# A change to a kernel

A Trainium2 kernel in Tile for eight cores. Each change is traced through the code before it is run; then its result is given, and at the end why.

## The inputs

From the reference program:

~~~python
D_MODEL = 1024
BATCH = 1
SEQ = 256
DEPTH = 2
N_A_LAYERS = DEPTH // 2
N_B_LAYERS = DEPTH - N_A_LAYERS
HGRN_EXPAND = 128
HGRN_HEADS = D_MODEL // HGRN_EXPAND
HGRN_DK = HGRN_EXPAND
HGRN_DV = D_MODEL // HGRN_HEADS
HGRN_D_KEY = HGRN_HEADS * HGRN_DK
HGRN_D_VAL = HGRN_HEADS * HGRN_DV
HGRN_CHUNK = 64
NSA_HEADS = 16
NSA_KV_HEADS = 4
NSA_GROUP = NSA_HEADS // NSA_KV_HEADS
NSA_HEAD_DIM = D_MODEL // NSA_HEADS
NSA_Q_WIDTH = NSA_HEADS * NSA_HEAD_DIM
N_BRANCH = 3
CMP_BLOCK = 32
CMP_STRIDE = 16
CMP_HIDDEN = 256
SEL_BLOCK = 64
N_SELECT = 16
WINDOW = 512
Q_BLOCK = 128
ROPE_THETA = 10000.0
FFN_HIDDEN = -(-8 * D_MODEL // (3 * 256)) * 256
EPS = 1e-6
NEG_INF = -1e30
FORCE_SCORE = 1e9
kernel_name = 'yoco_hgrn2_nsa_hybrid'
_drawn_inputs = setup_float32
def setup_float32(seed: int = 0) -> dict:
    key = jax.random.key(0)
    ks = jax.random.split(key, 24)
    D = D_MODEL
    def nrm(k, shape, scale):
        return jax.random.normal(k, shape, jnp.float32) * scale
    def gain(k, shape):
        return 1.0 + nrm(k, shape, 0.02)
    return {
        'x': nrm(ks[0], (BATCH, SEQ, D), 1.0),
        'c': nrm(ks[1], (BATCH, D), 1.0),
        'ada_w': nrm(ks[2], (2 * DEPTH, D, 3 * D), 0.5 * D ** -0.5),
        'ada_b': nrm(ks[3], (2 * DEPTH, 3 * D), 0.02),
        'norm_mix': gain(ks[4], (DEPTH, D)),
        'norm_ffn': gain(ks[5], (DEPTH, D)),
        'hgrn_w_in': nrm(ks[6], (N_A_LAYERS, D, 2 * HGRN_D_KEY + 2 * HGRN_D_VAL), D ** -0.5),
        'hgrn_lower_bounds': nrm(ks[7], (N_A_LAYERS, HGRN_D_KEY), 0.5),
        'hgrn_out_norm': gain(ks[8], (N_A_LAYERS, HGRN_DV)),
        'hgrn_w_out': nrm(ks[9], (N_A_LAYERS, HGRN_D_VAL, D), HGRN_D_VAL ** -0.5),
        'kv_ada_w': nrm(ks[10], (D, 2 * D), 0.5 * D ** -0.5),
        'kv_ada_b': nrm(ks[11], (2 * D,), 0.02),
        'kv_norm': gain(ks[12], (D,)),
        'nsa_w_kv': nrm(ks[13], (D, 2 * N_BRANCH * NSA_KV_HEADS * NSA_HEAD_DIM), D ** -0.5),
        'nsa_k_norm': gain(ks[14], (N_BRANCH, NSA_HEAD_DIM)),
        'cmp_pos': nrm(ks[15], (2, CMP_BLOCK, NSA_HEAD_DIM), 0.1),
        'cmp_w1': nrm(ks[16], (2, CMP_BLOCK * NSA_HEAD_DIM, CMP_HIDDEN), (CMP_BLOCK * NSA_HEAD_DIM) ** -0.5),
        'cmp_w2': nrm(ks[17], (2, CMP_HIDDEN, NSA_HEAD_DIM), CMP_HIDDEN ** -0.5),
        'nsa_w_q': nrm(ks[18], (N_B_LAYERS, D, NSA_Q_WIDTH + N_BRANCH * NSA_HEADS), D ** -0.5),
        'nsa_q_norm': gain(ks[19], (N_B_LAYERS, NSA_HEAD_DIM)),
        'nsa_w_out': nrm(ks[20], (N_B_LAYERS, NSA_Q_WIDTH, D), NSA_Q_WIDTH ** -0.5),
        'ffn_w_in': nrm(ks[21], (DEPTH, D, 2 * FFN_HIDDEN), D ** -0.5),
        'ffn_w_out': nrm(ks[22], (DEPTH, FFN_HIDDEN, D), FFN_HIDDEN ** -0.5),
    }
def setup_float32(seed=0):
    import zlib
    import numpy as np
    out = dict(_drawn_inputs(seed))
    spreads = {}
    factors = {'norm_mix': 8.0,
     'norm_ffn': 6.905,
     'hgrn_out_norm': 8.0,
     'kv_ada_b': 8.0,
     'kv_norm': 24.347,
     'nsa_k_norm': 23.483,
     'cmp_pos': 26.454,
     'nsa_q_norm': 23.612}
    for name, (base, spread) in spreads.items():
        noise = np.random.default_rng([zlib.crc32(name.encode()), seed]).standard_normal(out[name].shape)
        drawn = base * np.exp(spread * noise) if base else spread * noise
        out[name] = __import__('jax').numpy.asarray(drawn.astype(out[name].dtype))
    for name, factor in factors.items():
        out[name] = (out[name] * factor).astype(out[name].dtype)
    return out
def setup_inputs():
    return {k: jnp.asarray(v).astype(jnp.bfloat16) for k, v in setup_float32(0).items()}
~~~

## The kernel

This version passes the check below. Parts that the changes do not touch are left out, as marked.

~~~python
import numpy as np
from concourse import mybir
import concourse.bass as bass
F32 = mybir.dt.float32
F16 = mybir.dt.float16
BF = mybir.dt.bfloat16
AF = mybir.ActivationFunctionType
OP = mybir.AluOpType
AX = mybir.AxisListType
G8 = [list(range(8))]
EPS = 1e-6
NEG = -1e30
LE, SI = "natural_log_exp_and_others", "silu_and_others"
def input_shard_spec():
    c = ("core_a", "core_b", "hbm")
    return {
        "c": (None, c),
        "ada_w": (None, c, None),
        "kv_ada_w": (c, None),
        "hgrn_w_out": (None, None, c),
        "nsa_w_out": (None, None, c),
        "ffn_w_out": (None, c, None),
    }
# ... lines 24 to 49 left out
def kernel(tc, ins, outs):
    nc = tc.nc
    E_ = mybir.EngineType
    tabs = [nc.inline_tensor(a, name=f"tab{i}") for i, a in enumerate(host_tables())]
    with tc.sbuf_pool(name="w", bufs=1) as wp, tc.sbuf_pool(name="s", bufs=1) as sp, tc.psum_pool(name="ps", bufs=1) as pp:
        with tc.manual_schedule(engines={E_.PE, E_.Activation, E_.DVE, E_.Pool, E_.SP}):
# ... lines 56 to 59 left out
            dst = {n: sp.tile(shp, dt, name=n) for n, shp, dt in spec}
            with tc.collective(replica_groups=G8, shared_outs=[d[:] for d in dst.values()], sems=len(dst)) as cc:
                body(tc, nc, ins, outs, tabs, wp, sp, pp, cc, dst, dict(zip(dst, cc.sems)))
def body(tc, nc, ins, outs, tabs, wp, sp, pp, cc, dst, sems):
    V, S, PE, PO, SY = nc.vector, nc.scalar, nc.tensor, nc.gpsimd, nc.sync
    out = outs[0]
    def sb(shape, dt, name, tag=None):
        return sp.tile(shape, dt, name=name, tag=tag or name)
    def bank(i, shape, dt=F32):
        return pp.tile(shape, dt, name=f"bank{i}", tag=f"b{i}")
    def load(dst, src, after=None, eng=SY):
        i = eng.dma_start(out=dst, in_=src)
        if after is not None:
            tc.add_manual_dep(i.ins, after.ins.name, mybir.DependencyInfo(mybir.DependencyClass.Sync, mybir.DependencyReason.DATA), reason="load order")
        return i
# ... lines 75 to 77 left out
    ada2 = [wp.tile([128, 2, 3072], BF, name=f"ada{i}", tag=f"ada{i}") for i in range(2)]
    ada = [ada2[l // 2][:, l % 2] for l in range(4)]
# ... lines 80 to 86 left out
    pid = SY.partition_id()
# ... lines 88 to 91 left out
    hw = wp.tile([128, 8, 4, 128], BF, name="hw", tag="hw")
    hsrc = ins["hgrn_w_in"][0].rearrange("(k p) (q h c) -> p k q h c", p=128, q=4, h=8)
    def load_hw(q, k0, k1, after=None):
        load(hw[:, k0:k1, q], hsrc[:, k0:k1, q, bass.ds(pid, 1), :].rearrange("p k h c -> p k (h c)"), after=after)
    load_hw(1, 0, 4)
# ... lines 97 to 106 left out
    A = sb([128, 3, 128], F16, "A")
# ... lines 108 to 112 left out
    vcz = sb([64, 128], F16, "vcz")
# ... lines 114 to 120 left out
    junk = [bank(7, [128, 512])]
    def W(n):
        for _ in range(n):
            PE.matmul(junk[0][:], wsrc[:, 0:128], wsrc[:], start=True, stop=True)
    def allgather(name, src, pat="R p f -> S p R f"):
        d = dst[name]
        n = cc.remote_dma_broadcast_einops(d[:], src[:], remote_sem=sems[name], repeat=pat)
        cc.wait_inc(sems[name], n, acquire=[d[:]])
        return d
    def gather2(name, src):
        return [allgather(name + "ab"[h], src[h]) for h in range(2)]
    def alltoall(name, src):
        d = dst[name]
        n = cc.remote_dma_broadcast_einops(d[:], src[:], remote_sem=sems[name], rearrange="R p S f -> S p R f")
        cc.wait_inc(sems[name], n, acquire=[d[:]])
        return d
# ... lines 137 to 146 left out
    vpid = V.partition_id()
    ppid = PO.partition_id()
    id16 = sb([128, 128], F16, "id16")
    def modpart(bk, cols):
        ps = bank(bk, [128, len(cols), 2])
        for i, (w, j) in enumerate(cols):
            PE.matmul(ps[:, i], w[:, j * 128:(j + 1) * 128], chl[:], start=True, stop=True)
        return ps
    ps0 = modpart(0, [(ada[0], j) for j in range(16)])
    mp0 = sb([128, 16], F32, "mp0")
    i_mp0 = V.tensor_reduce(mp0[:], ps0[:], axis=AX.X, op=OP.add)
    mr0 = allgather("mr0", mp0)
    PO.tensor_copy(id16[:], idb[:])
    W(3)
    load_hw(1, 4, 8, i_mp0)
    for q in (0, 2, 3):
        load_hw(q, 0, 8)
    wkv = wp.tile([128, 8, 6, 64], BF, name="wkv")
    ksrc = ins["nsa_w_kv"].rearrange("(k p) (j h c) -> p k j h c", p=128, j=6, h=4)
    wq = wp.tile([128, 8, 128], BF, name="wq")
    wg48 = wp.tile([128, 8, 48], BF, name="wg48")
    def load_wkv(lo, hi, after=None):
        for s_, j in list(enumerate((2, 4, 0, 1, 3, 5)))[lo:hi]:
            load(wkv[:, :, s_], ksrc[:, :, j, bass.ds(pid // 2, 1), :].rearrange("p k h c -> p k (h c)"), after=after)
            after = None
    cw2 = wp.tile([128, 2, 2, 64], BF, name="cw2")
    hgain = sb([128, 1], BF, "hgain")
    load(hgain[:], ins["hgrn_out_norm"].rearrange("o p -> p o"))
    tb = sb([128, 384 + 64 + 256], BF, "tb")
    load(tb[:], tabs[1][:])
    t_lm = tb[:, 0:384]
    t_cm = tb[:, 384:448]
    t_tri2 = tb[:, 448:704].rearrange("p (a b) -> p a b", a=2)
    load(ada[0][:, 2048:3072], ins["ada_w"][0][:, 2048:3072])
    load(ada[1], ins["ada_w"][1])
    hwo = wp.tile([128, 8, 128], BF, name="hwo")
    load(hwo[:], ins["hgrn_w_out"][0].rearrange("(k p) c -> p k c", p=128))
    fwi, fwo = [], []
    fsrc = ins["ffn_w_in"].rearrange("l (k p) (t h m) -> l p k t h m", p=128, t=2, h=8)
    def load_fwi(l):
        wi = wp.tile([128, 8, 2, 352], BF, name=f"fwi{l}", tag="fwi0")
        for t in range(2):
            load(wi[:, :, t], fsrc[l][:, :, t, bass.ds(pid, 1), :].rearrange("p k h m -> p k (h m)"))
        fwi.append(wi)
    def load_fwo(l, after=None):
        wo = wp.tile([128, 3, 1024], BF, name=f"fwo{l}", tag="fwo0")
        load(wo[:, 0:2], ins["ffn_w_out"][l, 0:256].rearrange("(m p) d -> p m d", p=128), after=after)
        load(wo[0:96, 2], ins["ffn_w_out"][l, 256:352])
        fwo.append(wo)
    load_fwi(0)
    ss0 = sb([128, 2, 2], F32, "ss0")
    r0 = sb([128, 2], F32, "r0")
    sqj = sb([128, 2, 1024], BF, "sqj", "F4")
    xo = sb([128, 2, 128], BF, "xo")
    dgx = sb([128, 2, 128], F16, "dgx")
    for j in range(2):
# ... lines 203 to 205 left out
    S.activation(r0[:], ss0[:, 0], AF.Ln, scale=1.0 / 1024, bias=eps[:])
    S.activation(r0[:], r0[:], AF.Exp, scale=-0.5)
    for j in range(2):
        V.tensor_scalar(dgx[:, j], idb[:], r0[:, j:j + 1], None, OP.mult)
    V.tensor_copy(xo[:], xt[:].rearrange("p j (h c) -> p j h c", h=8)[:, :, bass.ds(vpid, 1), :].rearrange("p j h c -> p j (h c)"))
    psv = bank(6, [128, 256], BF)
    PE.transpose(psv[:, 0:128], vec1[:], idb[:])
    vT = sb([128, 192], F32, "vT")
    V.tensor_copy(vT[:, 0:128], psv[:, 0:128])
    W(3)
    psx = [bank(1 + i, [128, 2, 256]) for i in range(4)]
# ... lines 217 to 224 left out
    m0 = sb([128, 16], F32, "m0")
    V.tensor_reduce(m0[:], mr0[:].rearrange("p r c -> p c r"), axis=AX.X, op=OP.add)
    V.tensor_tensor(m0[:], m0[:], vT[:, 0:16], OP.add)
    gs0 = sb([128, 8], F32, "gs0")
    V.scalar_tensor_tensor(gs0[:], m0[:, 8:16], 1.0, vT[:, 96:104], OP.add, OP.mult)
    hT = sb([128, 8, 256], F16, "hT", "C4")
    for k in range(8):
# ... lines 232 to 236 left out
    def proj(bk, q):
        ps = bank(bk, [128, 256])
        for k in (0, 2, 1, 3, 4, 6, 5, 7):
            PE.matmul(ps[:], hw[:, k, q], hT[:, k], start=(k == 0), stop=(k == 7))
        return ps
# ... lines 242 to 258 left out
    N = Nx[:, 1:257]
    V.tensor_tensor_scan(N, ones2[:], spf[:], 0.0, OP.mult, OP.add)
    S.activation(cq[:], cq[:], AF.Exp, scale=-1.0)
    P = sb([128, 256], F32, "P")
# ... lines 263 to 267 left out
    X = sb([128, 8, 256], F16, "X", "D4")
    Dl = sb([128, 6, 256], F32, "Dl", "G6")
    spz = sb([128, 256], F32, "spz")
    def levels(eng, lo, hi):
        for l in range(lo, hi):
            b = (32, 16, 8, 4, 2, 1)[l]
            n = 128 // b
            gv = N.rearrange("p (n t b) -> p n t b", t=2, b=b)
            pv = P[:].rearrange("p (n t b) -> p n t b", t=2, b=b)
            dv = Dl[:, l].rearrange("p (n t b) -> p n t b", t=2, b=b)
            gm = gv[:, :, 0, b - 1:b].to_broadcast([128, n, b])
            eng.tensor_tensor(dv[:, :, 0], pv[:, :, 0], gm, OP.subtract)
            eng.tensor_tensor(dv[:, :, 1], gm, gv[:, :, 1], OP.subtract)
    def times_q(lo, hi):
        for l in range(lo, hi):
            b = 128 >> l
            xv = X[:, l].rearrange("p (n t b) -> p n t b", t=2, b=b)[:, :, 1]
            V.tensor_tensor(xv, xv, qb[:].rearrange("p (n t b) -> p n t b", t=2, b=b)[:, :, 1], OP.mult)
# ... lines 286 to 327 left out
    Ds = sb([128, 2, 32], F16, "Ds")
    S.activation(cg[:], cg[:], AF.Exp)
    S.activation(cg[:], cg[:], AF.Ln, bias=1.0)
    with nc.allow_low_precision("sum of disjoint masked terms"):
        V.tensor_reduce(Ds[:].rearrange("p j t -> p (j t)"), Dm[:].rearrange("p l t -> p t l"), axis=AX.X, op=OP.add)
    for i in range(4):
        eng = V.tensor_copy if i % 2 else S.copy
        eng(A[32 * i:32 * i + 32, 0::2, 32 * i:32 * i + 32], Ds[32 * i:32 * i + 32])
    mp1 = sb([128, 32], F32, "mp1")
    i_mp1 = V.tensor_reduce(mp1[:], psm1[:], axis=AX.X, op=OP.add)
    mr1 = allgather("mr1", mp1)
    load_wkv(0, 1, i_mp1)
    S.activation(cg[:], cg[:], AF.Exp, scale=-1.0)
    gain32 = sb([128, 1], F32, "gain32")
    V.tensor_copy(gain32[:], hgain[:])
# ... lines 343 to 354 left out
    psr = [bank((4, 6)[h], [128, 128]) for h in range(2)]
    for h in range(2):
        S.activation(sqo[:, tk[h]], pso[:, tk[h]], AF.Square)
        PE.matmul(psr[h][:], onesb, sqo[:, tk[h]], start=True, stop=True)
    V.tensor_tensor(og[:], pso[:], sgg[:], OP.mult)
    for h in range(2):
        S.activation(rbo[:, tk[h]], psr[h][:], AF.Ln, scale=1.0 / 128, bias=eps[:])
        S.activation(rbo[:, tk[h]], rbo[:, tk[h]], AF.Exp, scale=-0.5)
        i_oT = V.tensor_tensor(oT[h][:], og[:, tk[h]], rbo[:, tk[h]], OP.mult)
    oG = gather2("oG", oT)
    W(6)
    load_wkv(1, 2, i_oT)
    md = sb([128, 112], F32, "md")
    V.tensor_reduce(md[:, 16:48], mr1[:].rearrange("p r c -> p c r"), axis=AX.X, op=OP.add)
    V.tensor_tensor(md[:, 16:48], md[:, 16:48], vT[:, 16:48], OP.add)
    gates = sb([128, 4], F32, "gates")
    V.tensor_copy(gates[:, 0:1], md[:, bass.ds(vpid + 16, 1)])
    gsc = sb([128, 4, 8], F32, "gsc")
    shc = sb([128, 4, 8], F16, "shc")
    def scale_shift(i, sc, sh, gn):
        V.scalar_tensor_tensor(gsc[:, i], md[:, sc:sc + 8], 1.0, vT[:, gn:gn + 8], OP.add, OP.mult)
        V.tensor_copy(shc[:, i], md[:, sh:sh + 8])
    V.tensor_copy(gates[:, 1:2], md[:, bass.ds(vpid + 40, 1)])
    scale_shift(0, 32, 24, 112)
    def ffn_scaled(l, i, plan):
        if plan[0] is None:
            fws.append(wp.tile([128, 8, 704], F16, name=f"fws{l}", tag="ada0"))
        for k, eng in plan[1:]:
            src = fwi[l][:, k].rearrange("p t m -> p (t m)")
            if eng is S:
                S.activation(fws[l][:, k], src, AF.Copy, scale=gsc[:, i, k:k + 1])
            else:
                eng.tensor_scalar(fws[l][:, k], src, gsc[:, i, k:k + 1], None, OP.mult)
    fws = []
    ffn_scaled(0, 0, [None, (0, S), (1, V), (2, V), (3, V)])
    xh = [[sb([128, 128], F16, f"xh{i}{h}") for h in range(2)] for i in range(3)]
    toks = [slice(0, 128), slice(128, 256)]
    def new_x(ps, gi, xi, fill=None, between=None):
        gt = gates[:, gi:gi + 1]
        xg = []
        for h in range(2):
            if h == 1 and between is not None:
                between()
            V.scalar_tensor_tensor(xh[xi][h][:], ps[h][:], gt, xT[:, toks[h]] if xi == 0 else xh[xi - 1][h][:], OP.mult, OP.add)
            xg.append(allgather(f"xG{xi}" + "ab"[h], xh[xi][h]))
        sqh = sb([128, 256], BF, f"sqh{xi}", "sqh")
        pss = bank(6, [128, 2])
# ... lines 402 to 407 left out
        ssp = sb([128, 2], F32, f"ssp{xi}")
        i_s = S.copy(ssp[:], pss[:])
        st = allgather(f"st{xi}", ssp)
        if fill is not None:
            fill(1)
        return xg, st, (i_s if xi == 2 else i_)
    def rms(st, xi):
        r = sb([128, 2], F32, f"rx{xi}")
        V.tensor_reduce(r[:], st[:].rearrange("p r c -> p c r"), axis=AX.X, op=OP.add)
        S.activation(r[:], r[:], AF.Ln, scale=1.0 / 1024, bias=eps[:])
        S.activation(r[:], r[:], AF.Exp, scale=-0.5)
        return r
    def outproj(w, src, gi, xi, fill=None):
        ps = [bank((0, 1)[h], [128, 128]) for h in range(2)]
        for h in range(2):
            for k in range(8):
                PE.matmul(ps[h][:], w[:, k], src[h][:, k], start=(k == 0), stop=(k == 7))
        return new_x(ps, gi, xi, fill)
    bps = {}
    def ffn_bias(l, i, ms):
        if l not in bps:
            bps[l] = bank(2, [128, 3, 2, 64])
        for m in ms:
            M = 128 if m < 2 else 96
            for t in range(2):
                for k in range(8):
                    PE.matmul(bps[l][0:M, m, t], fwi[l][:, k, t, m * 128:m * 128 + M], shc[:, i, k:k + 1].to_broadcast([128, 64]), start=(k == 0), stop=(k == 7))
        if 2 not in ms:
            return None
        bc = sb([128, 3, 2], F32, f"bc{l}")
        S.copy(bc[:, 0:2], bps[l][:, 0:2, :, 0])
        S.copy(bc[0:96, 2], bps[l][0:96, 2, :, 0])
        return bc
    bc0 = []
    def fill0(part):
        if part == 0:
            ffn_scaled(0, 0, [1, (4, V), (5, V), (6, V), (7, V)])
            ffn_bias(0, 0, (0, 1))
            bc0.append(ffn_bias(0, 0, (2,)))
    xg0, st0, i_x1 = outproj(hwo, oG, 0, 0, fill0)
    tf = sb([128, 194], F32, "tf")
    t_cos = tf[:, 0:64].rearrange("p (j d) -> p j d", j=2)
    t_sin = tf[:, 64:128].rearrange("p (j d) -> p j d", j=2)
    t_nsin = tf[:, 128:192].rearrange("p (j d) -> p j d", j=2)
    t_valid = tf[:, 192:194]
    gk = sb([128, 3, 64], BF, "gk")
    gq = sb([128, 64], BF, "gq")
    vec2 = sb([56, 128], BF, "vec2")
    load(vec2[0:16], ins["kv_ada_b"].rearrange("(j p) -> j p", p=128), after=i_x1)
    load_fwo(0)
    load(vec2[16:24], ins["kv_norm"].rearrange("(j p) -> j p", p=128))
    load(vec2[24:56], ins["cmp_pos"].rearrange("v (j l) d -> (v j) (l d)", l=2))
    load(tf[:], tabs[2][:])
    load(gk[:], ins["nsa_k_norm"].rearrange("(o b) d -> o b d", o=1).to_broadcast([128, 3, 64]))
    load(gq[:], ins["nsa_q_norm"][:].to_broadcast([128, 64]))
    load(ada2[1][:, 0, 0:2048], ins["ada_w"][2][:, 0:2048])
    kvada = wp.tile([128, 2048], BF, name="kvada")
    load(kvada[:], ins["kv_ada_w"][:])
    load(wq[:], ins["nsa_w_q"][0].rearrange("(k p) c -> p k c", p=128)[:, :, bass.ds(pid * 128, 128)])
    load_wkv(2, 4)
    def ffn(l, xg, st, i, bc, mid):
        r = rms(st, 2 * l)
        S.preload_act_table_set(SI)
        dg = sb([128, 2, 128], F16, f"dg{l}")
        for h in range(2):
            V.tensor_scalar(dg[:, h], idb[:], r[:, h:h + 1], None, OP.mult)
        prb = bank(6, [128, 256])
        rb = sb([128, 256], F32, f"rb{l}", "rb")
        u = [sb([128, 3, 128], F16, f"u{l}{h}", f"u{h}") for h in range(2)]
        pab = {}
        for h in range(2):
            for m in range(3):
                M = 128 if m < 2 else 96
                ps = bank(3 * h + m, [128, 2, 128])
                for t in range(2):
                    for k in range(8):
                        PE.matmul(ps[0:M, t], fws[l][:, k, t * 352 + m * 128:t * 352 + m * 128 + M], xg[h][:, k], start=(k == 0), stop=(k == 7))
                pab[h, m] = ps
                if h == 0 and m == 2:
                    PE.matmul(prb[:], onesb, dg[:].rearrange("p a b -> p (a b)"), start=True, stop=True)
                    S.copy(rb[:], prb[:])
        for h in range(2):
            def last(m, M):
                V.scalar_tensor_tensor(u[h][0:M, m], t2s[m][0:M], bc[0:M, m, 1:2], t1s[m][0:M], OP.add, OP.mult)
            t1s, t2s = [], []
            for m in range(3):
                M = 128 if m < 2 else 96
                t1 = sb([128, 128], F32, f"t1_{l}{h}{m}", f"t1_{h}{m}")
                t2 = sb([128, 128], F32, f"t2_{l}{h}{m}", f"t2_{h}{m}")
                t1s.append(t1)
                t2s.append(t2)
                V.tensor_tensor(t1[0:M], pab[h, m][0:M, 0], rb[0:M, toks[h]], OP.mult)
                S.activation(t1[0:M], t1[0:M], AF.Silu, bias=bc[0:M, m, 0:1])
                V.tensor_tensor(t2[0:M], pab[h, m][0:M, 1], rb[0:M, toks[h]], OP.mult)
                if m:
                    last(m - 1, 128)
            last(2, 96)
            if h == 0 and mid is not None:
                mid()
        rcv = []
        for h in range(2):
            pay = sb([128, 8, 128], F16, f"pay{l}{h}", f"F{h}")
            pss = [bank(b_, [128, 4, 128]) for b_ in ((0, 1), (2, 3))[h]]
            for g in range(2):
                for c in range(4):
                    for m in range(2):
                        PE.matmul(pss[g][:, c], fwo[l][:, m, (4 * g + c) * 128:(4 * g + c + 1) * 128], u[h][:, m], start=(c == 0 and m == 0), stop=False)
            for g in range(2):
                for c in range(4):
                    PE.matmul(pss[g][:, c], fwo[l][0:96, 2, (4 * g + c) * 128:(4 * g + c + 1) * 128], u[h][0:96, 2], start=False, stop=(c == 3))
                eng = V.tensor_copy if g else S.copy
                i_ = eng(pay[:, 4 * g:4 * g + 4], pss[g][:])
            if h == 0 and l == 0:
                load_wkv(4, 5, i_)
            rcv.append(alltoall(f"rcv{l}" + "ab"[h], pay))
        return rcv
# ... lines 524 to 532 left out
    gkq = sb([16, 64], F32, "gkq")
    PO.tensor_tensor(gkq[:], gk[0:16, 0], gq[0:16], OP.mult)
    def mid0():
        psv3 = bank(6, [128, 64], BF)
        PE.transpose(psv3[:, 0:56], vec2[:], idb[0:56, 0:56])
        S.copy(vT[:, 128:184], psv3[:, 0:56])
        for a in range(2):
            PO.tensor_copy(vb[:, a], vT[:, (48, 128)[a]:(48, 128)[a] + 16])
            PO.tensor_copy(vg[:, a], vT[:, (104, 144)[a]:(104, 144)[a] + 8])
        PO.tensor_copy(posb[:].rearrange("p a b -> p (a b)"), vT[:, 152:184])
    vb = sb([128, 2, 16], F32, "vb")
    vg = sb([128, 2, 8], F32, "vg")
    posb = sb([128, 2, 16], F16, "posb")
    rcv = ffn(0, xg0, st0, 0, bc0[0], mid0)
    ps = modpart(6, [(ada[2], j) for j in range(16)] + [(kvada[:], j) for j in range(16)])
    W(1)
    S.preload_act_table_set(LE)
    mp2 = sb([128, 32], F32, "mp2")
    i_mp2 = V.tensor_reduce(mp2[:], ps[:], axis=AX.X, op=OP.add)
    mr2 = allgather("mr2", mp2)
    load(wg48[:], ins["nsa_w_q"][0].rearrange("(k p) c -> p k c", p=128)[:, :, 1024:1072], after=i_mp2)
    for a in range(2):
        PO.tensor_copy(KKl[:].rearrange("p v (n s) -> p v n s", s=16)[:, :, 17 * a, 0::2], posb[:, :, 8 * a:8 * a + 8])
    wS = wp.tile([128, 8, 512], F16, name="wS", tag="hw")
    wgS = wp.tile([128, 8, 6], F16, name="wgS")
# ... lines 558 to 563 left out
    md2 = sb([128, 2, 16], F32, "md2")
    xg, st1, i_x2 = new_x(ps2, 1, 1, None, lambda: V.tensor_reduce(md2[:].rearrange("p a b -> p (a b)"), mr2[:].rearrange("p r c -> p c r"), axis=AX.X, op=OP.add))
    V.tensor_tensor(md2[:], md2[:], vb[:], OP.add)
    V.scalar_tensor_tensor(gsc[:, 1:3], md2[:, :, 8:16], 1.0, vg[:], OP.add, OP.mult)
    V.tensor_copy(shc[:, 1:3], md2[:, :, 0:8])
    cw1 = wp.tile([128, 2, 16, 256], BF, name="cw1")
    load_wkv(5, 6, i_x2)
    after = None
    for v in range(2):
        load(cw1[:, v], ins["cmp_w1"][v].rearrange("(j p) h -> p j h", p=128), after=after)
        after = None
    for v in range(2):
        load(cw2[:, v], ins["cmp_w2"][v].rearrange("(a p) d -> p a d", p=128))
    nwo = wp.tile([128, 8, 128], BF, name="nwo")
    load(ada2[1][:, 0, 2048:3072], ins["ada_w"][2][:, 2048:3072])
    load(ada2[1][:, 1], ins["ada_w"][3])
    load(nwo[:], ins["nsa_w_out"][0].rearrange("(k p) c -> p k c", p=128))
    load_fwi(1)
    brow = sb([128, 518], F32, "brow")
    for k in range(8):
        if k in (2, 5):
            S.activation(wS[:, k, 0:128], wq[:, k], AF.Copy, scale=gsc[:, 1, k:k + 1])
            S.activation(wS[:, k, 128:256], wkv[:, k, 0:2].rearrange("p a b -> p (a b)"), AF.Copy, scale=gsc[:, 2, k:k + 1])
        else:
            eng = PO if k == 7 else V
            eng.tensor_scalar(wS[:, k, 0:128], wq[:, k], gsc[:, 1, k:k + 1], None, OP.mult)
            eng.tensor_scalar(wS[:, k, 128:256], wkv[:, k, 0:2].rearrange("p a b -> p (a b)"), gsc[:, 2, k:k + 1], None, OP.mult)
    wg = wp.tile([128, 8, 3, 2], BF, name="wg")
    for br in range(3):
        PO.tensor_copy(wg[:, :, br], wg48[:].rearrange("p k (b h) -> p k b h", b=3)[:, :, br, bass.ds(ppid * 2, 2)])
    PO.tensor_tensor(wgS[:], wg[:].rearrange("p k a b -> p k (a b)"), gsc[:, 1].unsqueeze(2).to_broadcast([128, 8, 6]), OP.mult)
    PO.tensor_scalar(wS[:, 7, 256:384], wkv[:, 7, 2:4].rearrange("p a b -> p (a b)"), gsc[:, 2, 7:8], None, OP.mult)
    for k in range(8):
        PO.tensor_scalar(wS[:, k, 384:512], wkv[:, k, 4:6].rearrange("p a b -> p (a b)"), gsc[:, 2, k:k + 1], None, OP.mult)
    psb = bank(1, [128, 256])
    def bias_mm(o, i, w):
        for k in range(8):
            PE.matmul(o, shc[:, i, k:k + 1].to_broadcast([128, 128]), w(k), start=(k == 0), stop=(k == 7))
    bias_mm(psb[:, 0:128], 1, lambda k: wq[:, k])
    bias_mm(psb[:, 128:256], 2, lambda k: wkv[:, k, 0:2].rearrange("p a b -> p (a b)"))
    S.copy(brow[:, 0:256], psb[:])
    pst = [bank((4, 2)[j], [128, 256]) for j in range(2)]
    r1 = rms(st1, 1)
# ... lines 607 to 617 left out
    PT = sb([128, 2, 4, 64], F16, "PT", "G6")
    KV = sb([128, 2, 2, 64], F16, "KV")
# ... lines 620 to 630 left out
    def pt_qk(j):
        V.scalar_tensor_tensor(f2(PT[:, j]), pst[j][:, 0:256], r1[:, j:j + 1], brow[:, 0:256], OP.mult, OP.add)
        S.activation(f2(sqk[:, j]), f2(PT[:, j]), AF.Square)
    psB = bank(6, [128, 3, 134])
    pvv = []
    def proj_b():
        bias_mm(psB[:, 2, 0:128], 2, lambda k: wkv[:, k, 2:4].rearrange("p a b -> p (a b)"))
        bias_mm(psB[:, 2, 128:134], 1, lambda k: wg[:, k].rearrange("p a b -> p (a b)"))
        for j in range(2):
            for k in range(8):
                PE.matmul(psB[:, j, 0:128], xg[j][:, k], wS[:, k, 256:384], start=(k == 0), stop=(k == 7))
            for k in range(8):
                PE.matmul(psB[:, j, 128:134], xg[j][:, k], wgS[:, k], start=(k == 0), stop=(k == 7))
    def pt_kv():
        for j in range(2):
            V.scalar_tensor_tensor(f2(KV[:, j]), psB[:, j, 0:128], r1[:, j:j + 1], brow[:, 256:384], OP.mult, OP.add)
    def pt_g():
        for j in range(2):
            V.scalar_tensor_tensor(gl[:, j], psB[:, j, 128:134], r1[:, j:j + 1], brow[:, 384:390], OP.mult, OP.add)
        PO.tensor_scalar(ge[:].rearrange("p j b h -> p j (b h)"), gl[:], -1.0, 40.0, OP.mult, OP.min)
    def proj_v(part):
        if part == 2:
            pvv.append(bank(5, [128, 3, 128]))
            bias_mm(pvv[0][:, 2], 2, lambda k: wkv[:, k, 4:6].rearrange("p a b -> p (a b)"))
        else:
            for k in range(8):
                PE.matmul(pvv[0][:, part], xg[part][:, k], wS[:, k, 384:512], start=(k == 0), stop=(k == 7))
    def pt_vw():
        ps = pvv[0]
        for j in range(2):
            V.scalar_tensor_tensor(f2(vw[:, j]), ps[:, j], r1[:, j:j + 1], brow[:, 390:518], OP.mult, OP.add)
    def red(j):
        V.tensor_reduce(rn[:, j], sqk[:, j], axis=AX.X, op=OP.add)
    def ln_exp(j):
        S.activation(rn[:, j], rn[:, j], AF.Ln, scale=1.0 / 64, bias=eps[:])
        S.activation(rn16[:, j], rn[:, j], AF.Exp, scale=-0.5)
    def p_n(j):
        V.tensor_tensor(pn[:, j], PT[:, j], rn16[:, j].unsqueeze(2).to_broadcast([128, 4, 64]), OP.mult)
    def rope(j):
        V.tensor_tensor(ra[:, j], pn[:, j], rc[:, j], OP.mult)
        V.tensor_tensor(rbb[:, j, :, 0:32], pn[:, j, :, 32:64], rs[:, j, :, 0:32], OP.mult)
        V.tensor_tensor(rbb[:, j, :, 32:64], pn[:, j, :, 0:32], rs[:, j, :, 32:64], OP.mult)
        V.tensor_tensor(qr[:, j], ra[:, j, 0:2], rbb[:, j, 0:2], OP.add)
        dup = lambda a: a.unsqueeze(2).to_broadcast([128, 2, 2, 64])
        V.tensor_tensor(kr[:, j], dup(ra[:, j, 2:4]), dup(rbb[:, j, 2:4]), OP.add)
    ptc = [bank((3, 4)[v], [128, 256], F16) for v in range(2)]
    ptr = [bank(1, [128, 4, 128], F16)]
    qkT = [sb([128, 4, 128], F16, f"qkT{j}") for j in range(2)]
    def tr_c(j):
        for v in range(2):
            for l in range(2):
                PE.transpose(ptc[v][64 * l:64 * l + 64, j * 128:(j + 1) * 128], KV[:, j, v], id16[:])
    def tr_qk(j):
        if j:
            ptr.append(bank(6, [128, 4, 128], F16))
        PE.transpose(ptr[j][:, 3], f2(pn[:, j, 0:2]), id16[:])
        PE.transpose(ptr[j][:, 0], f2(qr[:, j]), id16[:])
        for b in range(2):
            PE.transpose(ptr[j][:, 1 + b], kr[:, j, b].rearrange("p a b -> p (a b)"), id16[:])
    mx = sb([128, 2, 2, 2], F32, "mx")
    nmx = sb([128, 2, 2, 2], F32, "nmx")
    den = sb([128, 2, 2, 2], F32, "den")
    p0 = sb([128, 2, 2, 128], F16, "p0")
    p1 = sb([128, 2, 2, 256], F16, "p1")
    psS = {}
    def scores(j, hs_=(0, 1)):
        n = 128 * (j + 1)
        for h in hs_:
            ps = bank((0, 1, 2, 4)[2 * j + h], [128, 2, n])
            psS[j, h] = ps
            hs = slice(64 * h, 64 * h + 64)
            for b in range(2):
                for jk in range(j + 1):
                    PE.matmul(ps[:, b, jk * 128:(jk + 1) * 128], qkT[j][hs, 0], qkT[jk][hs, 1 + b], start=(b == 0 and jk == 0), stop=False)
            PE.matmul(ps[:, :, j * 128:(j + 1) * 128], idb[:], t_tri2, start=False, stop=True)
    def maxes(j, hs_=(0, 1)):
        for h in hs_:
            V.tensor_reduce(mx[:, j, h], psS[j, h][:], axis=AX.X, op=OP.max)
            V.tensor_scalar(nmx[:, j, h], mx[:, j, h], -0.125, None, OP.mult)
    def exps(j, hs_=(0, 1)):
        for h in hs_:
            for b in range(2):
                S.activation((p0, p1)[j][:, h, b], psS[j, h][:, b], AF.Exp, scale=0.125, bias=nmx[:, j, h, b:b + 1], accum_out=den[:, j, h, b:b + 1])
    def compress(psc, v):
        kv_ = KKl[:, v].rearrange("p (n s) -> p n s", s=16)
        for a in range(2):
            for j in range(16):
                rhs, o = (kv_[:, 0:16, 2 * j], psc[:, v, a, 0:16]) if j < 8 else (kv_[:, 2:18, 2 * j - 16], psc[:, v, a, 1:17])
                PE.matmul(o, cw1[:, v, j, a * 128:(a + 1) * 128], rhs, start=False, stop=(v == 1 and a == 1 and j == 15))
    ge = sb([128, 2, 3, 2], F32, "ge")
    proj_b()
    pt_qk(0)
    red(0)
    ln_exp(0)
    pt_qk(1)
    p_n(0)
    red(1)
    ln_exp(1)
    rope(0)
    tr_qk(0)
    S.copy(brow[:, 256:390], psB[:, 2])
    S.copy(qkT[0][:], ptr[0][:])
    pt_kv()
    tr_c(0)
    tr_c(1)
    p_n(1)
    for v, cp in ((0, S.copy), (1, V.tensor_copy)):
        cp(KKl[0:64, v, 16:272], ptc[v][0:64])
        cp(KKl[64:128, v, 16:271], ptc[v][64:128, 1:256])
    scores(0)
    rope(1)
    pt_g()
    psc = bank(3, [128, 2, 2, 17])
    PE.matmul(psc[:].rearrange("p v a c -> p (v a c)"), id16[:], pc[:].rearrange("p a b c -> p (a b c)")[:, 0:68], start=True, stop=False)
    compress(psc, 0)
    tr_qk(1)
    V.tensor_copy(qkT[1][:], ptr[1][:])
    maxes(0)
    exps(0, (0,))
    proj_v(2)
    scores(1)
    S.activation(ge[:], ge[:], AF.Exp)
    maxes(1, (0,))
    exps(0, (1,))
    compress(psc, 1)
    proj_v(0)
    proj_v(1)
    gval = sb([128, 2, 2], F32, "gval")
    posh = sb([128, 4], F32, "posh")
    zc = sb([128, 4, 15], F32, "zc")
    ec = sb([128, 4, 15], F32, "ec")
    hc = sb([128, 2, 15], F16, "hc")
    coef = sb([128, 2, 2, 2], F32, "coef")
    dgc = sb([128, 8, 128], F16, "dgc")
    pT0 = sb([128, 2, 2, 128], F16, "pT0")
    pT1 = [sb([128, 2, 2, 128], F16, f"pT1{h}") for h in range(2)]
    def weigh(j, engs):
        V.tensor_tensor(coef[:, j], ge[:, j, 1:3], den[:, j].rearrange("p h b -> p b h"), OP.mult)
        V.reciprocal(coef[:, j], coef[:, j])
        for n, eng in enumerate(engs):
            h, b = n // 2, n % 2
            if eng is S:
                S.activation(dgc[:, 4 * j + n], id16[:], AF.Copy, scale=coef[:, j, b, h:h + 1])
            else:
                eng.tensor_scalar(dgc[:, 4 * j + n], id16[:], coef[:, j, b, h:h + 1], None, OP.mult)
    psc4 = psc[:].rearrange("p v a c -> p (v a) c")
    V.tensor_reduce(posh[:], psc4[:, :, 0::16], axis=AX.X, op=OP.add)
    V.tensor_tensor(zc[:], psc4[:, :, 1:16], posh[:].unsqueeze(2).to_broadcast([128, 4, 15]), OP.add)
    V.tensor_scalar(ec[:], zc[:], -1.0, 40.0, OP.mult, OP.min)
    S.activation(ec[:], ec[:], AF.Exp)
    S.activation(ec[:], ec[:], AF.Ln, bias=1.0)
    S.activation(ec[:], ec[:], AF.Exp, scale=-1.0)
    maxes(1, (1,))
    exps(1, (0,))
    V.tensor_tensor(hc[:], zc[:, 0:2], ec[:, 0:2], OP.mult)
    dup = lambda a: a.unsqueeze(2).to_broadcast([128, 2, 2, 15])
    V.tensor_tensor(hcv[:].rearrange("p a (d c) -> p a d c", d=2)[:, :, :, 0:15], dup(zc[:, 2:4]), dup(ec[:, 2:4]), OP.mult)
    psc2 = bank(3, [128, 128])
    for a in range(2):
        PE.matmul(psc2[0:15, 0:64], hc[:, a], cw2[:, 0, a], start=(a == 0), stop=(a == 1))
    for a in range(2):
        PE.matmul(psc2[0:64, 64:128], hcv[:, a], cw2[:, 1, a], start=(a == 0), stop=(a == 1))
    V.tensor_scalar(ge[:], ge[:], 1.0, None, OP.add)
    weigh(0, (PO, PO, PO, PO))
    kss = sb([16, 1], F32, "kss")
    kcj = sb([16, 64], F32, "kcj")
    kdg = sb([16, 16], F16, "kdg")
    kc = sb([16, 2, 64], F16, "kc")
    S.activation(kcj[0:15], psc2[0:15, 0:64], AF.Square, accum_out=kss[0:15])
    S.activation(kss[0:15], kss[0:15], AF.Ln, scale=1.0 / 64, bias=eps[0:15])
    S.activation(kss[0:15], kss[0:15], AF.Exp, scale=-0.5)
    S.activation(kdg[0:15, 0:15], id16[0:15, 0:15], AF.Copy, scale=kss[0:15])
    d2 = lambda a: a.unsqueeze(1).to_broadcast([15, 2, 64])
    V.tensor_tensor(kc[0:15], d2(psc2[0:15, 0:64]), d2(gkq[0:15]), OP.mult)
    V.tensor_copy(vcz[0:15, 0:64], psc2[0:15, 64:128])
    V.tensor_copy(vcz[32:47, 64:128], psc2[32:47, 64:128])
    S.copy(brow[:, 390:518], pvv[0][:, 2])
    exps(1, (1,))
    pkc = bank(6, [128, 16])
    PE.matmul(pkc[:, 0:15], kc[0:15].rearrange("p a b -> p (a b)"), kdg[0:15, 0:15], start=True, stop=True)
    for h in range(2):
        V.tensor_copy(kcT[64 * h:64 * h + 64, h, 0:15], pkc[64 * h:64 * h + 64, 0:15])
    V.reciprocal(gval[:], ge[:, :, 0])
    V.tensor_tensor(gval[:], gval[:], t_valid.unsqueeze(2).to_broadcast([128, 2, 2]), OP.mult)
    psC = bank(3, [128, 64])
    PE.matmul(psC[:], idb[:], t_cm, start=True, stop=False)
    for j in range(2):
        PE.matmul(psC[:, 32 * j:32 * j + 32], qkT[j][:, 3], kcT[:].rearrange("p a b -> p (a b)"), start=False, stop=(j == 1))
    ps = modpart(7, [(ada[2], j) for j in range(16, 24)] + [(ada[3], j) for j in range(24)])
    junk[0] = bank(7, [128, 512])
    pb0 = bank(0, [128, 2, 2, 128])
    for h in range(2):
        for b in range(2):
            PE.matmul(pb0[:, h, b], p0[:, h, b], dgc[:, 2 * h + b], start=True, stop=True)
    sc_ = sb([128, 4, 16], F32, "sc_")
    cmx = sb([128, 4], F32, "cmx")
    psC4 = psC[:].rearrange("p (a b) -> p a b", a=4)
    V.tensor_reduce(cmx[:], psC4, axis=AX.X, op=OP.max)
    V.tensor_tensor(sc_[:], psC4, cmx[:].unsqueeze(2).to_broadcast([128, 4, 16]), OP.subtract)
    S.activation(sc_[:], sc_[:], AF.Exp, scale=0.125)
    weigh(1, (V, V, S, S))
    mp3 = sb([128, 32], F32, "mp3")
    V.tensor_reduce(mp3[:], ps[:], axis=AX.X, op=OP.add)
    mr3 = allgather("mr3", mp3)
    cden = sb([128, 2, 2], F32, "cden")
    V.tensor_reduce(cden[:].rearrange("p j h -> p (j h)"), sc_[:], axis=AX.X, op=OP.add)
    V.reciprocal(cden[:], cden[:])
    V.tensor_tensor(cden[:], cden[:], gval[:], OP.mult)
    V.tensor_tensor(pc[:, :, :, 0:16], sc_[:].rearrange("p (j h) c -> p j h c", j=2), cden[:].unsqueeze(3).to_broadcast([128, 2, 2, 16]), OP.mult)
    S.copy(pT0[:], pb0[:])
    pb1 = [bank((1, 2)[h], [128, 2, 2, 128]) for h in range(2)]
    for h in range(2):
        for b in range(2):
            for jk in range(2):
                PE.matmul(pb1[h][:, b, jk], p1[:, h, b, jk * 128:(jk + 1) * 128], dgc[:, 4 + 2 * h + b], start=True, stop=True)
    pTc = sb([64, 2, 128], F16, "pTc")
    pbc = bank(3, [128, 2, 128], F16)
    for j in range(2):
        PE.transpose(pbc[0:64, j], pc[:, j].rearrange("p a b -> p (a b)"), id16[:])
    pt_vw()
    S.copy(pT1[0][:], pb1[0][:])
    V.tensor_copy(pT1[1][:], pb1[1][:])
    S.copy(pTc[:], pbc[0:64])
    V.tensor_reduce(md[:, 64:96], mr3[:].rearrange("p r c -> p c r"), axis=AX.X, op=OP.add)
    V.tensor_tensor(md[:, 64:96], md[:, 64:96], vT[:, 64:96], OP.add)
    V.tensor_copy(gates[:, 2:3], md[:, bass.ds(vpid + 64, 1)])
    V.tensor_copy(gates[:, 3:4], md[:, bass.ds(vpid + 88, 1)])
    scale_shift(3, 80, 72, 120)
    psoo = [bank((0, 4)[j], [128, 128]) for j in range(2)]
    oT2 = [sb([128, 128], F16, f"oU{j}") for j in range(2)]
    for j in range(2):
        for h in range(2):
            for b in range(2):
                for jk in range(j + 1):
                    PE.matmul(psoo[j][64 * h:64 * h + 64], vw[:, jk, b], pT0[:, h, b] if j == 0 else pT1[h][:, b, jk], start=(b == 0 and jk == 0), stop=False)
        PE.matmul(psoo[j][:], vcz[:], pTc[:, j], start=False, stop=True)
        S.copy(oT2[j][:], psoo[j][:])
    oG2 = gather2("oH", oT2)
    ffn_scaled(1, 3, [None] + [(k, S if k in (1, 3) else V) for k in range(7)])
    ffn_bias(1, 3, (0,))
    bc1 = []
    def fill1(part):
        if part == 0:
            ffn_scaled(1, 3, [1, (7, V)])
            bc1.append(ffn_bias(1, 3, (1, 2)))
    xg, st2, i_x3 = outproj(nwo, oG2, 2, 2, fill1)
    load_fwo(1, i_x3)
    dgt = sb([128, 128], F16, "dgt")
# ... lines 879 to 882 left out
    for j in range(2):
# ... lines 884 to 887 left out
        V.tensor_copy(fin[:], pf[j][:])
        og_ = allgather("outg" + "ab"[j], fin)
        SY.dma_start(out=out[0, j * 128:(j + 1) * 128], in_=og_[:].rearrange("p r c -> p (r c)"))
~~~

## The check

Each version is built for the chip and then run in the instruction-level simulator with its race detector on. The run must end, and the outputs must be finite and agree with the reference within bounds. A version can fail by a data race, a semaphore race, a deadlock, NaN or inf, wrong values, a read of memory that it has not written, or a refusal by the build. The simulator fills memory that was never written with NaN and refuses most reads of bytes that still belong to an earlier tile. Tile gives a tile its slot at its first write; tiles of one tag take their slots in the order in which the code first writes them, while other ready work may be reordered; a deadlock over slots is found when the kernel is built.

## Change 1, to the kernel above

~~~diff
--- before.py
+++ after.py
@@ -183,11 +183,11 @@
     load(hwo[:], ins["hgrn_w_out"][0].rearrange("(k p) c -> p k c", p=128))
     fwi, fwo = [], []
     fsrc = ins["ffn_w_in"].rearrange("l (k p) (t h m) -> l p k t h m", p=128, t=2, h=8)
-    def load_fwi(l):
-        wi = wp.tile([128, 8, 2, 352], BF, name=f"fwi{l}", tag="fwi0")
-        for t in range(2):
-            load(wi[:, :, t], fsrc[l][:, :, t, bass.ds(pid, 1), :].rearrange("p k h m -> p k (h m)"))
-        fwi.append(wi)
+    def load_fwi(l, ts=(0, 1), after=None):
+        if len(fwi) == l:
+            fwi.append(wp.tile([128, 8, 2, 352], BF, name=f"fwi{l}", tag="fwi0"))
+        for t in ts:
+            load(fwi[l][:, :, t], fsrc[l][:, :, t, bass.ds(pid, 1), :].rearrange("p k h m -> p k (h m)"), after=after)
     def load_fwo(l, after=None):
         wo = wp.tile([128, 3, 1024], BF, name=f"fwo{l}", tag="fwo0")
         load(wo[:, 0:2], ins["ffn_w_out"][l, 0:256].rearrange("(m p) d -> p m d", p=128), after=after)
@@ -364,6 +364,9 @@
     oG = gather2("oG", oT)
     W(6)
     load_wkv(1, 2, i_oT)
+    nwo = wp.tile([128, 8, 128], BF, name="nwo")
+    nsrc = ins["nsa_w_out"][0].rearrange("(k p) c -> p k c", p=128)
+    load(nwo[:, 0:4], nsrc[:, 0:4])
     md = sb([128, 112], F32, "md")
     V.tensor_reduce(md[:, 16:48], mr1[:].rearrange("p r c -> p c r"), axis=AX.X, op=OP.add)
     V.tensor_tensor(md[:, 16:48], md[:, 16:48], vT[:, 16:48], OP.add)
@@ -465,6 +468,7 @@
     load(kvada[:], ins["kv_ada_w"][:])
     load(wq[:], ins["nsa_w_q"][0].rearrange("(k p) c -> p k c", p=128)[:, :, bass.ds(pid * 128, 128)])
     load_wkv(2, 4)
+    load(nwo[:, 4:8], nsrc[:, 4:8])
     def ffn(l, xg, st, i, bc, mid):
         r = rms(st, 2 * l)
         S.preload_act_table_set(SI)
@@ -574,11 +578,9 @@
         after = None
     for v in range(2):
         load(cw2[:, v], ins["cmp_w2"][v].rearrange("(a p) d -> p a d", p=128))
-    nwo = wp.tile([128, 8, 128], BF, name="nwo")
     load(ada2[1][:, 0, 2048:3072], ins["ada_w"][2][:, 2048:3072])
     load(ada2[1][:, 1], ins["ada_w"][3])
-    load(nwo[:], ins["nsa_w_out"][0].rearrange("(k p) c -> p k c", p=128))
-    load_fwi(1)
+    load_fwi(1, (0,))
     brow = sb([128, 518], F32, "brow")
     for k in range(8):
         if k in (2, 5):
@@ -682,8 +684,10 @@
                 PE.transpose(ptc[v][64 * l:64 * l + 64, j * 128:(j + 1) * 128], KV[:, j, v], id16[:])
     def tr_qk(j):
         if j:
-            ptr.append(bank(6, [128, 4, 128], F16))
+            ptr.append(bank(7, [128, 4, 128], F16))
         PE.transpose(ptr[j][:, 3], f2(pn[:, j, 0:2]), id16[:])
+        if j == 0:
+            proj_v(2)
         PE.transpose(ptr[j][:, 0], f2(qr[:, j]), id16[:])
         for b in range(2):
             PE.transpose(ptr[j][:, 1 + b], kr[:, j, b].rearrange("p a b -> p (a b)"), id16[:])
@@ -731,6 +735,7 @@
     S.copy(brow[:, 256:390], psB[:, 2])
     S.copy(qkT[0][:], ptr[0][:])
     pt_kv()
+    W(1)
     tr_c(0)
     tr_c(1)
     p_n(1)
@@ -738,23 +743,16 @@
         cp(KKl[0:64, v, 16:272], ptc[v][0:64])
         cp(KKl[64:128, v, 16:271], ptc[v][64:128, 1:256])
     scores(0)
+    maxes(0)
+    exps(0)
+    S.copy(brow[:, 390:518], pvv[0][:, 2])
     rope(1)
-    pt_g()
     psc = bank(3, [128, 2, 2, 17])
     PE.matmul(psc[:].rearrange("p v a c -> p (v a c)"), id16[:], pc[:].rearrange("p a b c -> p (a b c)")[:, 0:68], start=True, stop=False)
     compress(psc, 0)
+    compress(psc, 1)
     tr_qk(1)
-    V.tensor_copy(qkT[1][:], ptr[1][:])
-    maxes(0)
-    exps(0, (0,))
-    proj_v(2)
-    scores(1)
-    S.activation(ge[:], ge[:], AF.Exp)
-    maxes(1, (0,))
-    exps(0, (1,))
-    compress(psc, 1)
     proj_v(0)
-    proj_v(1)
     gval = sb([128, 2, 2], F32, "gval")
     posh = sb([128, 4], F32, "posh")
     zc = sb([128, 4, 15], F32, "zc")
@@ -764,10 +762,11 @@
     dgc = sb([128, 8, 128], F16, "dgc")
     pT0 = sb([128, 2, 2, 128], F16, "pT0")
     pT1 = [sb([128, 2, 2, 128], F16, f"pT1{h}") for h in range(2)]
-    def weigh(j, engs):
-        V.tensor_tensor(coef[:, j], ge[:, j, 1:3], den[:, j].rearrange("p h b -> p b h"), OP.mult)
-        V.reciprocal(coef[:, j], coef[:, j])
-        for n, eng in enumerate(engs):
+    def weigh(j, hs_, engs):
+        for h in hs_:
+            V.tensor_tensor(coef[:, j, :, h], ge[:, j, 1:3, h], den[:, j, h], OP.mult)
+            V.reciprocal(coef[:, j, :, h], coef[:, j, :, h])
+        for n, eng in zip([2 * h + b for h in hs_ for b in range(2)], engs):
             h, b = n // 2, n % 2
             if eng is S:
                 S.activation(dgc[:, 4 * j + n], id16[:], AF.Copy, scale=coef[:, j, b, h:h + 1])
@@ -777,11 +776,13 @@
     V.tensor_reduce(posh[:], psc4[:, :, 0::16], axis=AX.X, op=OP.add)
     V.tensor_tensor(zc[:], psc4[:, :, 1:16], posh[:].unsqueeze(2).to_broadcast([128, 4, 15]), OP.add)
     V.tensor_scalar(ec[:], zc[:], -1.0, 40.0, OP.mult, OP.min)
+    V.tensor_copy(qkT[1][:], ptr[1][:])
+    pt_g()
     S.activation(ec[:], ec[:], AF.Exp)
     S.activation(ec[:], ec[:], AF.Ln, bias=1.0)
     S.activation(ec[:], ec[:], AF.Exp, scale=-1.0)
-    maxes(1, (1,))
-    exps(1, (0,))
+    S.activation(ge[:], ge[:], AF.Exp)
+    scores(1)
     V.tensor_tensor(hc[:], zc[:, 0:2], ec[:, 0:2], OP.mult)
     dup = lambda a: a.unsqueeze(2).to_broadcast([128, 2, 2, 15])
     V.tensor_tensor(hcv[:].rearrange("p a (d c) -> p a d c", d=2)[:, :, :, 0:15], dup(zc[:, 2:4]), dup(ec[:, 2:4]), OP.mult)
@@ -791,7 +792,10 @@
     for a in range(2):
         PE.matmul(psc2[0:64, 64:128], hcv[:, a], cw2[:, 1, a], start=(a == 0), stop=(a == 1))
     V.tensor_scalar(ge[:], ge[:], 1.0, None, OP.add)
-    weigh(0, (PO, PO, PO, PO))
+    weigh(0, (0, 1), (PO, PO, PO, PO))
+    maxes(1, (0,))
+    ps = modpart(7, [(ada[2], j) for j in range(16, 24)] + [(ada[3], j) for j in range(24)])
+    junk[0] = bank(7, [128, 512])
     kss = sb([16, 1], F32, "kss")
     kcj = sb([16, 64], F32, "kcj")
     kdg = sb([16, 16], F16, "kdg")
@@ -802,22 +806,23 @@
     S.activation(kdg[0:15, 0:15], id16[0:15, 0:15], AF.Copy, scale=kss[0:15])
     d2 = lambda a: a.unsqueeze(1).to_broadcast([15, 2, 64])
     V.tensor_tensor(kc[0:15], d2(psc2[0:15, 0:64]), d2(gkq[0:15]), OP.mult)
-    V.tensor_copy(vcz[0:15, 0:64], psc2[0:15, 64:128])
-    V.tensor_copy(vcz[32:47, 64:128], psc2[32:47, 64:128])
-    S.copy(brow[:, 390:518], pvv[0][:, 2])
-    exps(1, (1,))
+    maxes(1, (1,))
+    exps(1, (0,))
     pkc = bank(6, [128, 16])
     PE.matmul(pkc[:, 0:15], kc[0:15].rearrange("p a b -> p (a b)"), kdg[0:15, 0:15], start=True, stop=True)
     for h in range(2):
         V.tensor_copy(kcT[64 * h:64 * h + 64, h, 0:15], pkc[64 * h:64 * h + 64, 0:15])
-    V.reciprocal(gval[:], ge[:, :, 0])
-    V.tensor_tensor(gval[:], gval[:], t_valid.unsqueeze(2).to_broadcast([128, 2, 2]), OP.mult)
+    V.tensor_copy(vcz[0:15, 0:64], psc2[0:15, 64:128])
+    V.tensor_copy(vcz[32:47, 64:128], psc2[32:47, 64:128])
+    mp3 = sb([128, 32], F32, "mp3")
+    i_mp3 = V.tensor_reduce(mp3[:], ps[:], axis=AX.X, op=OP.add)
+    mr3 = allgather("mr3", mp3)
+    load_fwi(1, (1,), i_mp3)
     psC = bank(3, [128, 64])
     PE.matmul(psC[:], idb[:], t_cm, start=True, stop=False)
     for j in range(2):
         PE.matmul(psC[:, 32 * j:32 * j + 32], qkT[j][:, 3], kcT[:].rearrange("p a b -> p (a b)"), start=False, stop=(j == 1))
-    ps = modpart(7, [(ada[2], j) for j in range(16, 24)] + [(ada[3], j) for j in range(24)])
-    junk[0] = bank(7, [128, 512])
+    proj_v(1)
     pb0 = bank(0, [128, 2, 2, 128])
     for h in range(2):
         for b in range(2):
@@ -827,35 +832,38 @@
     psC4 = psC[:].rearrange("p (a b) -> p a b", a=4)
     V.tensor_reduce(cmx[:], psC4, axis=AX.X, op=OP.max)
     V.tensor_tensor(sc_[:], psC4, cmx[:].unsqueeze(2).to_broadcast([128, 4, 16]), OP.subtract)
+    V.reciprocal(gval[:], ge[:, :, 0])
+    V.tensor_tensor(gval[:], gval[:], t_valid.unsqueeze(2).to_broadcast([128, 2, 2]), OP.mult)
     S.activation(sc_[:], sc_[:], AF.Exp, scale=0.125)
-    weigh(1, (V, V, S, S))
-    mp3 = sb([128, 32], F32, "mp3")
-    V.tensor_reduce(mp3[:], ps[:], axis=AX.X, op=OP.add)
-    mr3 = allgather("mr3", mp3)
+    exps(1, (1,))
+    weigh(1, (0,), (V, V))
     cden = sb([128, 2, 2], F32, "cden")
     V.tensor_reduce(cden[:].rearrange("p j h -> p (j h)"), sc_[:], axis=AX.X, op=OP.add)
     V.reciprocal(cden[:], cden[:])
     V.tensor_tensor(cden[:], cden[:], gval[:], OP.mult)
     V.tensor_tensor(pc[:, :, :, 0:16], sc_[:].rearrange("p (j h) c -> p j h c", j=2), cden[:].unsqueeze(3).to_broadcast([128, 2, 2, 16]), OP.mult)
+    pt_vw()
+    weigh(1, (1,), (V, V))
     S.copy(pT0[:], pb0[:])
     pb1 = [bank((1, 2)[h], [128, 2, 2, 128]) for h in range(2)]
-    for h in range(2):
+    def pb1_(h):
         for b in range(2):
             for jk in range(2):
                 PE.matmul(pb1[h][:, b, jk], p1[:, h, b, jk * 128:(jk + 1) * 128], dgc[:, 4 + 2 * h + b], start=True, stop=True)
+    pb1_(0)
     pTc = sb([64, 2, 128], F16, "pTc")
     pbc = bank(3, [128, 2, 128], F16)
     for j in range(2):
         PE.transpose(pbc[0:64, j], pc[:, j].rearrange("p a b -> p (a b)"), id16[:])
-    pt_vw()
+    pb1_(1)
+    S.copy(pTc[:], pbc[0:64])
     S.copy(pT1[0][:], pb1[0][:])
+    V.tensor_reduce(md[:, 64:96], mr3[:].rearrange("p r c -> p c r"), axis=AX.X, op=OP.add)
     V.tensor_copy(pT1[1][:], pb1[1][:])
-    S.copy(pTc[:], pbc[0:64])
-    V.tensor_reduce(md[:, 64:96], mr3[:].rearrange("p r c -> p c r"), axis=AX.X, op=OP.add)
-    V.tensor_tensor(md[:, 64:96], md[:, 64:96], vT[:, 64:96], OP.add)
+    PO.tensor_tensor(md[:, 64:96], md[:, 64:96], vT[:, 64:96], OP.add)
+    scale_shift(3, 80, 72, 120)
     V.tensor_copy(gates[:, 2:3], md[:, bass.ds(vpid + 64, 1)])
     V.tensor_copy(gates[:, 3:4], md[:, bass.ds(vpid + 88, 1)])
-    scale_shift(3, 80, 72, 120)
     psoo = [bank((0, 4)[j], [128, 128]) for j in range(2)]
     oT2 = [sb([128, 128], F16, f"oU{j}") for j in range(2)]
     for j in range(2):
~~~

### Trace

1. Hunks in order.
- `load_fwi` gains `ts` and `after`; the tile is made when `len(fwi) == l` (tag fwi0).
- `nwo` is created early and loaded in halves; its old load goes. `load_fwi(1, (0,))` now loads half of fwi1.
- `ptr[1]` moves from bank 6 to bank 7; `proj_v(2)` moves into `tr_qk(0)`.
- `W(1)` is added before `tr_c(0)` (bank 7).
- maxes(0), exps(0) and the brow 390:518 copy come earlier; `pt_g`, `scores(1)`, `proj_v(1)` come later; `compress(psc, 1)` is earlier.
- `weigh` takes heads `hs_`; coef is computed per head.
- `modpart(7)`, mp3 and mr3 are earlier; fwi1's second half is loaded after `i_mp3`.
- gval, vcz, `pt_vw` and pb1 are reordered; the md addition goes to Pool.

2. Loader arithmetic. `load_fwi(0)`: len 0 == 0, append, load t=0,1. `load_fwi(1, (0,))`: len 1 == 1, append, load t=0. `load_fwi(1, (1,), i_mp3)`: len 2 != 1, load t=1 into the same tile. Both halves are written before `ffn_scaled(1, 3, ...)` and `ffn_bias(1, 3, ...)` read them. The fwi0 slot is free because fwi0's readers are in `fill0` and before.

3. Can SP stall for ever on `i_mp3`? mp3 needs `modpart(7)`, which needs `ada2[1]`; those loads precede on SP. `allgather("mr3", mp3)` is written before the dependent load. The later SP work is `load_fwo(1, i_x3)` and the output. No cycle appears.

4. nwo: columns 0:4 are loaded after `load_wkv(1, 2, i_oT)`, 4:8 after `load_wkv(2, 4)`. Together they cover k = 0..7 before `outproj(nwo, ...)`. The tag and its 2 KiB per partition are unchanged.

5. Bank 7. Old junk is written by `W(1)`; then `ptr[1]` by `tr_qk(1)`; then `ps` by `modpart(7)`; then new junk. Does any W touch old junk after `ptr[1]`? In the printed lines none lies between, and `junk[0] = bank(7, ...)` follows `modpart`. `ptr[1]` is read by `V.tensor_copy(qkT[1][:], ptr[1][:])`, written before `modpart(7)`. `ps` is read by mp3 before `outproj`, so a W in the unseen part of `new_x` comes after it. Lines 558 to 563 and 607 to 630 are left out, so whether they use bank 7 cannot be told; no printed line makes old junk stale.

6. Bank 6. psB is read by the brow copy, `pt_kv`, and now late by `pt_g`. The next writer is `pkc`, written after `pt_g`. With `ptr[1]` gone to bank 7, no bank 6 tile is needed while psB is live. Had `ptr[1]` stayed there, `pt_g` behind `tr_qk(1)` would have formed a cycle through `qkT[1]`; the move closes that.

7. Bank 5. `proj_v(2)` runs after the first transpose of `tr_qk(0)`, appends pvv and writes part 2. Weights 4:6 come from `load_wkv(4, 5, i_)` and `load_wkv(5, 6, i_x2)`, already issued. Then `S.copy(brow[:, 390:518], ...)`, then `proj_v(0)`, later `proj_v(1)`. Does each new `start` harm earlier parts? The Trainium skill states that the first matmul clears bits over the bank, not data. Each group is finished before the next starts, so 2, 0 and 1 survive. `pt_vw` reads all after `proj_v(1)`, with brow already written.

8. Other banks. Bank 3: ptc[0], psc, psc2, psC, pbc. Both compress calls precede posh and zc; the last matmul has v=1, a=1, j=15. psc2's readers (kcj, kc, vcz) precede psC; psC's readers (cmx, sc_) precede pbc. Bank 4: pst[0], ptc[1], scores(1) head 1, psoo[1]; exps(1,(1,)) is before psoo. Bank 2: pst[1], scores(1) head 0, pb1[1], then `ffn_bias`; exps(1,(0,)) precedes pb1. Banks 0 and 1: both heads of exps(0) precede pb0 and pb1[0]. Tags stay in write order.

9. A queue cycle around `scores(1)`? Tensor order: scores(0), psc, compress 0 and 1, tr_qk(1), proj_v(0), scores(1), psc2, modpart, pkc, psC, proj_v(1), pb0. Vector order: maxes(0), rope(1), posh, zc, ec, the qkT[1] copy, pt_g, hc, hcv, ge+1, weigh(0), maxes(1,0), kc, maxes(1,1), kcT, vcz, mp3, cmx. tr_qk(1) needs rope(1), which needs only maxes(0). psc2 needs hc, which needs ec from Scalar. Scalar: exps(0), brow, ec chain, ge Exp, kss chain, exps(1,0), sc_ Exp, exps(1,1). Ge Exp needs Pool's ge, written in `pt_g`. Every edge points backwards in the text.

10. `weigh` by hand. For j=1, hs_=(0,): `ge[:, 1, 1:3, 0]` is [128, 2] over branch; `den[:, 1, 0]` is [128, 2] over b; the result goes to `coef[:, 1, :, 0]`. n = 0, 1 gives dgc 4, 5. With hs_=(1,), n = 2, 3 gives dgc 6, 7. j=0 zips four indices with four Pool entries. den[1, 0] comes from exps(1,(0,)), den[1, 1] from exps(1,(1,)), each before its use. pb1_(0) reads dgc 4, 5 and pb1_(1) reads 6, 7. `ge` has had Exp and +1 by then, gval included.

11. md on Pool: all operands are SBUF F32, so the PSUM ban for that engine does not apply. The Vector reduce writes md 64:96, Pool adds, then `scale_shift(3, 80, 72, 120)` reads 80:88 and 72:80 on Vector and so waits for Pool's one instruction. Do the register-indexed gate reads escape? They follow on Vector, whose queue the Trainium skill gives as strict FIFO; they issue after that wait.

12. pTc, pT0 and pT1 are written before psoo. vcz rows 0:15 and 32:47 are written from psc2 before psC takes the bank. pc is overwritten only after its use in the psc matmul, ordered through psc, zc and later steps.

13. Forecast: no fault follows from the printed lines. The riskiest access is `ptr[1]` in bank 7 between old junk and `modpart(7)`; the qkT[1] copy placed before `modpart`, with junk renewed afterwards, closes it. The remaining doubt is the unseen use of bank 7. The version is expected to pass.

Verdict before the run: it passes the check (chance of passing: 88 in 100).

### Result

The version passed the check.

## Why change 1 passed

A near version deadlocked:

~~~text
concourse.bass_interp.DeadlockException: Deadlock detected!
Tile bank6_1312 (needed by I-1313, InstMatmult from kernel.py::688) is waiting for a slot of tag 'b6' of pool 'ps' (bufs=1); all of that tag's slots are held by bank6_1117.
If the tiles on a line above must be live at the same time, raise bufs= for their tag or give some of them another tag.
Core 0, ins I-1314, InstMatmult from kernel.py::691 deadlocked waiting for instruction I-1313, InstMatmult from kernel.py::688 to start in instruction I-1314
Core 0, ins I-1315, InstMatmult from kernel.py::693 deadlocked waiting for instruction I-1313, InstMatmult from kernel.py::688 to start in instruction I-1315
[cut]
~~~

From that version to this one:

~~~diff
--- before.py
+++ after.py
@@ -685,5 +685,5 @@
     def tr_qk(j):
         if j:
-            ptr.append(bank(6, [128, 4, 128], F16))
+            ptr.append(bank(7, [128, 4, 128], F16))
         PE.transpose(ptr[j][:, 3], f2(pn[:, j, 0:2]), id16[:])
         if j == 0:
~~~

The place that could most easily break is the second tile of `ptr`. The change moves `pt_g()` below `tr_qk(1)`, and `pt_g()` holds the last reads of `psB`, the tile in bank 6. Tag `b6` has one slot, from `pp`'s `bufs=1`.

In the near version `ptr[1]` also asked for bank 6. Its first transpose, `PE.transpose(ptr[j][:, 3], ...)`, needed the slot. The slot needed `pt_g()` on Vector. There `pt_g()` is written behind `V.tensor_copy(qkT[1][:], ptr[1][:])`, which needs that transpose. Vector is in the `manual_schedule` set, so the written order stands.

The message states the slot wait: I-1313 waits for tag `b6`, held by `bank6_1117`, and I-1314 and I-1315 queue behind it. `bank6_1117` is `psB`: every line from `psB = bank(6, [128, 3, 134])` to `tr_qk(1)` is printed, and no other tile of tag `b6` is made between them. The message does not name its readers.

`bank(7, [128, 4, 128], F16)` removes that wait. In the printed lines the earlier tenant of bank 7 is `junk`, which nothing reads. Bank 6 is then next asked for by `pkc`, after `pt_g()`. Bank 7's next tenant, `modpart(7, ...)`, comes after the `qkT[1]` copy. In the passing kernel before the change, `pt_g()` stood before `tr_qk(1)`, and that order protected bank 6.

The deciding rule is that, with `bufs=1`, a tag has one live tile until that tile's last access, here the reads of `psB` in `pt_g()`; the single slot comes from the code's `bufs=1` and its holder from the message.

The trace in hindsight. Step 6 decided it: it listed the late `pt_g()` among `psB`'s readers and named the cycle through `qkT[1]` that bank 6 would have closed, which the near version's run bears out.

Step 9 has a false clause: "rope(1), which needs only maxes(0)". `rope(1)` reads `pn[:, 1]`, written by `p_n(1)`, with `rc` and `rs`; it reads nothing that `maxes(0)` writes, which merely stands ahead of it on Vector. The conclusion survives, because `p_n(1)` is also written earlier.

Step 7's "`pt_vw` reads all" is false as well: `pt_vw` reads only `ps[:, j]` for j = 0 and 1, and part 2 reaches it through `brow[:, 390:518]`. Its conclusion stands, because that copy is written earlier.

Step 5 left open what lines 558 to 563, 607 to 617, 620 to 630 (its "607 to 630" wrongly counts the printed lines 618 and 619) and the hidden part of `new_x` do with bank 7. The pass settles that they cause no fault in the simulator. A chip was not run.

To carry over. When a change moves a tile's last reader below the first write of the next tile with the same `bufs=1` tag, check whether that reader now stands, on an engine in the `manual_schedule` set, behind an instruction that consumes the new tile; if so, the two deadlock, and one cure is to write the reader ahead of that instruction again, another to give the new tile another bank whose earlier accesses, writes as well as reads, have already been written.
